# A change to a kernel

A Trainium2 kernel in raw Bass. Each change is traced through the code before it is run; then its result is given, and at the end why.

## The inputs

From the reference program:

~~~python
D_MODEL = 1024
BATCH = 1
SEQ = 256
DEPTH = 2
N_MIXERS = 2
HEAD_DIM = 64
N_HEADS = D_MODEL // HEAD_DIM
N_KV = 4
GQA = N_HEADS // N_KV
ROT_DIM = HEAD_DIM // 4
ROPE_THETA = 500000.0
NORM_EPS = 1e-6
Q_W = N_HEADS * HEAD_DIM
KV_W = N_KV * HEAD_DIM
CMP_LEN = 32
CMP_STRIDE = 16
CMP_HID = 4 * HEAD_DIM
SEL_BLOCK = 64
SEL_COUNT = 8
WINDOW = 256
NSA_Q_BLOCK = 32
NSA_IN = 2 * Q_W + 6 * KV_W + 3 * N_HEADS
MOBA_BLOCK = 256
MOBA_TOPK = 3
MOBA_Q_BLOCK = 8
MOBA_IN = 2 * Q_W + 2 * KV_W
N_A = (DEPTH + 1) // 2
N_B = DEPTH // 2
DEPTH_2 = 1
FFN_HIDDEN = 2816
FFN_RESIDUAL_WEIGHT = 0.5
MLA_HEADS = 8
MLA_NOPE_DIM = 64
MLA_ROPE_DIM = 32
MLA_V_DIM = 64
Q_LORA_RANK = 192
KV_LORA_RANK = 128
ROPE_THETA_2 = 10000.0
MAX_POS_OFFSET = 1024
FOX_HEADS = 8
FOX_HEAD_DIM = 64
FOX_WIDTH = FOX_HEADS * FOX_HEAD_DIM
FOX_BF_MIN = 1.0
FOX_BF_MAX = 6.0
MLA_WIDTH = MLA_HEADS * MLA_V_DIM
Q_BLOCK = 128
RMS_EPS = 1e-6
IN_WIDTH = sum(IN_SPLIT_SIZES)
_drawn_inputs = setup_inputs
def setup_inputs(seed=0):
    out = dict(first_inputs(seed))
    for name, value in second_inputs(seed + 1).items():
        if name != "x":
            out[name + "_2"] = value
    return out
def setup_inputs(seed=0):
    import zlib
    import numpy as np
    out = dict(_drawn_inputs(seed))
    spreads = {}
    factors = {'norm_g': 8.0,
     'ada_b': 5.153,
     'nsa_q_norm': 8.0,
     'nsa_k_norm': 8.0,
     'nsa_cmp_pe': 7.2,
     'nsa_cmp_b1': 8.0,
     'nsa_gate_b': 8.0,
     'moba_q_norm': 8.0,
     'moba_k_norm': 8.0,
     'ffn1_norm_2': 6.582,
     'mix_norm_2': 8.0,
     'mla_q_lat_norm_2': 8.0,
     'mla_kv_lat_norm_2': 22.754,
     'mla_q_nope_gain_2': 22.884,
     'mla_q_rope_gain_2': 27.446,
     'mla_k_nope_gain_2': 21.895,
     'mla_k_rope_gain_2': 32.736,
     'fox_q_gain_2': 8.0,
     'fox_k_gain_2': 8.0,
     'b_gate_2': 64.0,
     'ffn2_norm_2': 25.868}
    for name, (base, spread) in spreads.items():
        noise = np.random.default_rng([zlib.crc32(name.encode()), seed]).standard_normal(out[name].shape)
        drawn = base * np.exp(spread * noise) if base else spread * noise
        out[name] = __import__('jax').numpy.asarray(drawn.astype(out[name].dtype))
    for name, factor in factors.items():
        out[name] = (out[name] * factor).astype(out[name].dtype)
    return out
~~~

## The kernel

This version passes the check below. Parts that the changes do not touch are left out, as marked.

~~~python
import numpy as np
import concourse.bass as bass
from concourse import mybir
from concourse.alu_op_type import AluOpType as ALU
from contextlib import ExitStack
F32, F32R, I32 = mybir.dt.float32, mybir.dt.float32r, mybir.dt.int32
ACT = mybir.ActivationFunctionType
AX = mybir.AxisListType
P = 128
D = 1024
S = 256
TT = S // P
# ... lines 13 to 20 left out
CPAD = 32
# ... lines 22 to 28 left out
NEG, FLOOR = -1e30, -1e29
# ... lines 30 to 68 left out
    units, at = [], 0
# ... lines 70 to 74 left out
    at, out = 0, {}
# ... lines 76 to 79 left out
COLS, NCOLS = layout([("c", KT), ("norm0", KT), ("norm1", KT), ("ada0", 3 * KT), ("ada1", 3 * KT),
                      ("ffn1", KT), ("mix", KT), ("ffn2", KT), ("gate_mla", KT), ("gate_fox", KT),
# ... lines 82 to 89 left out
CONST, NCONST = layout([("ident", P), ("ones", P), ("causal", S), ("pair", P // 2), ("parity", 2),
                        ("cmp_mask", TT * CPAD), ("upto", P), ("freq", NANG), ("fox_scale", 1)])
def shape_constants():
# ... lines 93 to 96 left out
    put("causal", np.where(np.arange(S)[None, :] - P <= p, 0.0, NEG))
# ... lines 98 to 101 left out
    put("cmp_mask", np.where(ok, 0.0, NEG).reshape(P, -1))
    put("upto", p <= np.arange(P)[None, :])
# ... lines 104 to 117 left out
    def at(self, key=0):
        return self.sem, self.values[key] if self.counted else 0
# ... lines 120 to 124 left out
    def wait_ge(self, sem, value):
        if self.met.get(sem.name, 0) < value:
            self.eng.wait_ge(sem, value)
            self.met[sem.name] = value
class Rehearsal:
    def then_inc(self, sem, by):
        return self
    def wait_ge(self, sem, value):
        return self
# ... lines 134 to 138 left out
def program(nc, wts, cols_d, rows_d, const_d, pos_d, gate_bias_d, x_d, out_d):
# ... lines 140 to 147 left out
    with ctx:
        def sb(name, shape, dt=F32, on=ctx):
            return on.enter_context(nc.sbuf_tensor(name, shape, dt))
        signals = []
        def signal(name, by=1):
            signals.append(Signal(ctx.enter_context(nc.semaphore(name)), by))
            return signals[-1]
# ... lines 155 to 178 left out
        unit_r, minus_r, mask_r = (sb(n, [P, P], F32R) for n in ("unit_r", "minus_r", "mask_r"))
        col = lambda n: cols[:, COLS[n][0]:COLS[n][1]]
        row = lambda n: rows[:, ROWS[n][0]:ROWS[n][1]]
        con = lambda n: const[:, CONST[n][0]:CONST[n][1]]
        table = lambda z, t: z[:, t, :, :].rearrange("p a f -> p (a f)")
        bcast = lambda a, shape: a.to_broadcast(shape)
        ident, ones = con("ident"), con("ones")
# ... lines 186 to 195 left out
        mix = ExitStack()
        tokq = sb("tokq", [P, TT, 1024], on=mix)
        qs = sb("qs", [P, NH, S], F32R, on=mix)
        kh, kl = (sb(n, [P, NKV, 2, S], F32R, on=mix) for n in ("kh", "kl"))
        tokv = sb("tokv", [P, TT, 8, HD + 2], on=mix)
        zs = sb("zs", [P, 16, S], on=mix)
        soft_t = [sb(f"soft_t{i}", [P, 6 * P], on=mix) for i in range(2)]
        mx = sb("mx", [P, TT, NH, 2], F32R, on=mix)
        gate_row = sb("gate_row", [P, D], on=mix)
        gates = sb("gates", [P, TT, 3 * NH], on=mix)
        hid = sb("hid", [P, 2, 2, NKV, CPAD], on=mix)
        kc2 = sb("kc2", [P, 2, HD], on=mix)
        kc_hl = sb("kc_hl", [P, 2, P], F32R, on=mix)
        factors = sb("factors", [P, TT, 3, NH], on=mix)
        parts_of_o = sb("parts_of_o", [P, TT, 2, 3, HD], on=mix)
# ... lines 211 to 216 stand in the diff
        shifts = [sb(f"shifts{x_}", [P, 2, TT, P], F32R, on=mix) for x_ in range(2)]
        pc_t = zs[:, 8:8 + NKV, :]
        z_tok = zs[:, 0:8, :].rearrange("p (t k) s -> p t (k s)", t=TT)
        o_hi, o_lo = (qs[:, :, :].rearrange("p (k i) s -> p i k s", i=2)[:, i, :, :] for i in range(2))
        mix.close()
        ffn1 = ExitStack()
        ffn_a = {1: [sb(f"a1_{n}", [P, FT, S], F32R, on=ffn1) for n in ("hi", "lo")]}
        ffn_v = {1: [sb(f"act1_{n}", [P, 2, S], on=ffn1) for n in range(2)]}
        ffn_u = {1: [sb(f"up1_{n}", [P, 2, S], on=ffn1) for n in range(2)]}
        rs_row = {2: sb("rs_row2", [P, S], on=ffn1)}
        ffn1.close()
        mix2 = ExitStack()
        tokq2 = sb("tok2_q", [P, TT, MH * MQ], on=mix2)
        tokk2 = sb("tok2_k", [P, TT, MH * MQ], on=mix2)
# ... lines 231 to 252 left out
        fetched = [signal(f"w_raw{i}_in", 16) for i in range(NRAW)]
        eye_in, const_in, cols_in, pos_in, rows_in, x_in, bias0_in, bias1_in, out_stored = (
            signal(n, 16) for n in ("eye_in", "const_in", "cols_in", "pos_in", "rows_in", "x_in", "gate_bias0_in",
                                    "gate_bias1_in", "out_stored"))
        rounded, rested, streamed = (signal(n) for n in ("w_rounded", "w_rested", "w_streamed"))
        dve_step, act_step, pool_step = (signal(n) for n in ("dve_step", "act_step", "pool_step"))
        masks_done = signal("masks_done")
        filled, zeroed, cond_done, turns_reduced, cos_reduced, sin_done, cos_done, tables_done = (
            signal(n) for n in ("filled", "zeroed", "cond_done", "turns_reduced", "cos_reduced", "sin_done",
                                "cos_done", "tables_done"))
        ada_direct = signal("ada_direct")
        ada_scaled, ada_summed, ada_mac, ada_turned, ada_cols, ada_done, gate_row_done = (
            signal(n) for n in ("ada_scaled", "ada_summed", "ada_mac", "ada_turned", "ada_cols", "ada_done",
                                "gate_row_done"))
        x_scaled = signal("x_scaled")
        squared, norm_mean, norm_power, diag_done, x_turned, modulated, spread, h_rounded, h_rested = (
            signal(n) for n in ("squared", "norm_mean", "norm_power", "diag_done", "x_turned", "modulated",
                                "h_spread", "h_rounded", "h_rested"))
        hn_copied, hn_squared, hn_summed, hn_power, hn_scaled, hn_roped, heads_turned, heads_placed, mix_placed = (
            signal(n) for n in ("hn_copied", "hn_squared", "hn_summed", "hn_power", "hn_scaled", "hn_roped",
                                "heads_turned", "heads_placed", "mix_placed"))
        parity_even, parity_odd, tokens_paired, flat_done, cmp_used, gelu_done, cmp_down, kc_squared, kc_normed = (
            signal(n) for n in ("parity_even", "parity_odd", "tokens_paired", "flat_done", "cmp_used", "gelu_done",
                                "cmp_down", "kc_squared", "kc_normed"))
        kc_power, kc_doubled, kc_turned, kc_placed, vc_done, c_scored, c_masked, c_shifted, c_exped = (
            signal(n) for n in ("kc_power", "kc_doubled", "kc_turned", "kc_placed", "vc_done", "c_scored", "c_masked",
                                "c_shifted", "c_exped"))
        c_turned, pc_done, kc_rounded = signal("c_turned"), signal("pc_done"), signal("kc_rounded")
        gate_biased, gate_tanh, gates_turned, gates_done, z_tanh, z_done, v_done = (
            signal(n) for n in ("gate_biased", "gate_tanh", "gates_turned", "gates_done", "z_tanh", "z_done",
# ... lines 283 to 288 stand in the diff
            signal(n) for n in ("o_gated", "o_rounded", "o_rested", "o_evicted", "o_summed", "o_turned",
                                "heads_rounded"))
        y_gated, x_added, silu_done, act_done, a_rounded, a_rested = (
            signal(n) for n in ("y_gated", "x_added", "silu_done", "act_done", "a_rounded", "a_rested"))
        ffn_gated, ffn_upped, rs_spread, ffn_rowed = (
            signal(n) for n in ("ffn_gated", "ffn_upped", "rs_spread", "ffn_rowed"))
        lat_in, lat_squared, lat_power, lat_scaled, l_zeroed, half_b_done, kr_done, kr_spread = (
            signal(n) for n in ("lat_in", "lat_squared", "lat_power", "lat_scaled", "l_zeroed", "half_b_done",
                                "kr_done", "kr_spread"))
        f_folded, f_logged, f_done, f_summed, sums_done, lat_turned, lat_gained, l_rounded, l_rested = (
            signal(n) for n in ("f_folded", "f_logged", "f_done", "f_summed", "sums_done", "lat_turned", "lat_gained",
                                "l_rounded", "l_rested"))
        rs_headed, rs_rowed, g_scaled, fox_tail, g_tanh, mixed_fox, mixed_mla, mixed_sum, m_rounded, m_rested = (
            signal(n) for n in ("rs_headed", "rs_rowed", "g_scaled", "fox_tail", "g_tanh", "mixed_fox", "mixed_mla", "mixed_sum", "m_rounded", "m_rested"))
        heads = lambda z, tt, w: z[:, tt, 0:8 * w].rearrange("p (h d) -> p h d", d=w)
        kv = lambda tt, c0, n: tokk[:, tt, c0:c0 + n * HD].rearrange("p (h d) -> p h d", d=HD)
# ... lines 305 to 355 left out
        def turned_items(e_):
            return (banks[4 + e_][:, :].rearrange("p (a s) -> p a s", a=2),
                    banks[6][:, e_ * S:(e_ + 1) * S].rearrange("p (a s) -> p a s", a=2))
# ... lines 359 to 378 left out
        def tensor(e):
            w = Lane(e)
            def linear(name, pair, lhs, ready, tokens_out, free, k0=0, late=lambda k: [], between=None):
# ... lines 382 to 384 left out
                for j, u in enumerate(of[name]):
# ... lines 386 to 405 left out
                    for kk in range(0 if tokens_out else m):
                        for b in range(n // P):
# ... lines 408 to 410 left out
                            for i, (p, q) in enumerate(((0, 0), (0, 1), (1, 0))):
                                mm = e.matmul(o, ws[p], xs[q], start=(k + kk == 0 and i == 0 and b % 2 == 0),
                                              stop=(k + kk == kts - 1 and i == 2 and (b % 2 == 1 or b == n // P - 1)),
                                              skip_group_check=True)
# ... lines 415 to 426 left out
            def ada_columns(c, bank, free):
# ... lines 428 to 431 left out
                if n < 4:
                    for j in range(4):
                        mm = e.matmul(bank[:, j:j + 1], acc[:, j * P:(j + 1) * P], ones[:, 0:1],
                                      start=j == 0 and (c > 3 or not direct[c]), stop=j == 3, skip_group_check=True)
# ... lines 436 to 438 left out
            def ada_products(c, j, bank, free):
# ... lines 440 to 443 left out
                for kk in range(units[u][2]):
                    k = units[u][1] + kk
                    for b in range(4):
                        mm = e.matmul(bank[:, b:b + 1], raw[u % NRAW][:, kk * 512 + b * P:kk * 512 + (b + 1) * P],
                                      cond[:, k:k + 1], start=j == direct[c][0] and kk == 0 and b == 0, stop=False,
                                      skip_group_check=True)
# ... lines 450 to 468 left out
            def q_turns(name, p2, bank, free):
# ... lines 470 to 472 left out
                c0 = int(name[-1]) * 512 + p2 * 2 * P
                turn(bank, [((pp * TT + tt) * P, tokq[:, tt, c0 + pp * P:c0 + (pp + 1) * P])
# ... lines 475 to 481 left out
            def compress_up(i, bank, free):
                k = 0
                for u in of[f"cmp_w1_{i}"]:
# ... lines 485 to 489 left out
                    for kk in range(m):
                        for j in range(2):
                            mm = e.matmul(bank[:, j * P:j * P + NB], r[:, kk * 256 + j * P:kk * 256 + (j + 1) * P],
                                          flat[i][:, k + kk, :], start=(k + kk == 0 and j == 0),
                                          stop=(k + kk == CJ - 1 and j == 1), skip_group_check=True)
# ... lines 495 to 505 left out
            def compressed_scores(tt, banks_, free):
                for at in (heads_placed.at(("nsa_q1", 1)), kc_placed.at(), *free):
                    w.wait_ge(*at)
                for h in range(NH):
                    g, c0 = 2 * (h // 8) + h % 2, h % 8 * 2 * CPAD
                    mm = e.matmul(banks_[h // 8][:, c0:c0 + 2 * CPAD].rearrange("p (a n) -> p a n", a=2),
# ... lines 512 to 519 left out
            def maxima_scores(s, n, free):
                f = fillings[s][n]
                mask = bcast(mask_r[:, :].unsqueeze(1), [P, f["all"].shape[1], P])
# ... lines 523 to 526 left out
                if f["t"] == 0:
                    e.matmul(f["all"], unit_r[:, :], mask, start=True, stop=False, skip_group_check=True)
                for j, (o, q, k) in enumerate(f["items"]):
                    mm = e.matmul(o, q, k, start=f["t"] == 1 and j == 0, stop=f["t"] == 0 and j == len(f["items"]) - 1,
                                  skip_group_check=True)
                if f["t"] == 1:
                    mm = e.matmul(f["all"][:, :, P:S], unit_r[:, :], mask, start=False, stop=True,
                                  skip_group_check=True)
                mm.then_inc(*m_scored((s, n)))
            def filling_free(s, n, first):
                for m in range(n - 1, -1, -1):
                    if fillings[s][m]["bank"] == fillings[s][n]["bank"] and n not in first:
                        return m_reduced.at((s, m))
                return first[n]
            def turned_scores(s, i, x, free):
                it = slots[s][i]["items"][x]
                (ha, hb), (g, br) = it["heads"], it["keys"]
                oa, ob = turned_items(x)
                w.wait_ge(*(shift_done if i else shift_first).at((s, i, x)))
                for j, o in enumerate((oa, ob)):
                    for at in free[j]:
                        w.wait_ge(*at)
# ... lines 549 to 563 stand in the diff
                    for t in range(TT):
                        if x == 0:
                            for at in [o_evicted.at((s, i - 1, t))] if i else bank_free[1]:
                                w.wait_ge(*at)
                        for a, h in enumerate(it["heads"]):
                            o = ov[t][:, a, it["part"], 0:HD + 1]
                            mm = e.matmul(o, p[:, a * S + t * P:a * S + (t + 1) * P], v[0], start=True, stop=t == 0)
                            if t:
                                mm = e.matmul(o, p[:, 2 * S + a * P:2 * S + (a + 1) * P], v[1], start=False, stop=True)
                            if s == "nsa" and x == 1:
                                mm = e.matmul(ov[t][:, a, 0, 0:HD], pc_t[:, h // 2 % 4, t * P:(t + 1) * P],
                                              vc[:, group(h), :], start=True, stop=True)
                    mm.then_inc(*valued((s, i, x)))
                for i in range(n + 3):
                    if i < n:
                        turned_scores(s, i, 0, [[exped.at((s, i - 1, 0, 0))], [exped.at((s, i - 1, 1, 1))]] if i else
# ... lines 580 to 582 left out
                    if i < n:
                        turned_scores(s, i, 1, [[exped.at((s, i - 1, 1, 0))] if i else bank_free[0][2],
                                                [exped.at((s, i, 0, 1))]])
# ... lines 586 to 594 left out
            def attention(s, items, pt, qk_ready, v_ready, bank_free, o_free, hook):
                n = len(items)
                for i in range(n + 5):
                    hook(i, 0)
                    if i < n:
# ... lines 600 to 604 left out
                        e.matmul(bank[:, P:3 * P], it["q"](1), it["k"](S), start=True,
                                 stop=True).then_inc(*scored((s, i)))
# ... lines 607 to 615 left out
                    if 0 <= i - 5 < n:
# ... lines 617 to 622 left out
                        e.matmul(o, it["v"](0), p[:, 0:S], start=True, stop=False, skip_group_check=True)
                        e.matmul(o[:, P:S], it["v"](1), p[:, S:S + P], start=False, stop=True,
                                 skip_group_check=True).then_inc(*valued((s, j)))
# ... lines 626 to 648 left out
            for i in range(2):
# ... lines 650 to 653 left out
                w.wait_ge(*const_in.at())
                for g in range(NKV):
                    for tt in range(TT):
                        mm = e.matmul(banks[5 + i][:, g * P + tt * 64:g * P + (tt + 1) * 64],
                                      by_parity[:, tt, i * NKV + g, :, :].rearrange("p l d -> p (l d)"),
                                      con("pair"), start=True, stop=True)
# ... lines 660 to 706 left out
            outs = [linear("nsa_out1", 2, (o_hi, o_lo), o_two("nsa"), True, [exped.at(("nsa", 7, 1, 1))])]
# ... lines 708 to 723 left out
            def nsa_hook(i):
# ... lines 725 to 736 left out
                if i in (8, 10):
                    ada_columns(4 + i // 2, banks[6], ada_cols.at(8) if i == 10 else exped.at(("nsa", 7, 1, 1)))
# ... lines 739 to 784 left out
            def moba_hook(i):
# ... lines 786 to 789 left out
                if i == 4:
                    ada_columns(11, banks[6], exped.at(("moba", 3, 1, 1)))
# ... lines 792 to 798 left out
            plain_turns(2, (0, 1), "moba", [exped.at(("moba", 3, 0, 1)), exped.at(("moba", 3, 1, 1))])
            next(outs2[1])
            next(outs2[1])
            def feed_forward(f, i, p0, stage, free, up_free, row_free):
# ... lines 803 to 805 left out
                for n in range(FT // 2):
                    for j in linear(f"ffn{f}_up{n}", (p0 + n) % 2, (h_hi, h_lo), h_of(i), False,
# ... lines 808 to 810 left out
                        if j == 2 and n == 0:
                            for at in (diag_done.at((i, 1)), row_free, const_in.at()):
# ... lines 813 to 828 left out
            for j in linear("fox_q", 1, (h_hi, h_lo), h_of(3), True, [x_added.at(("ffn1", 1, 1))]):
                if j == 3:
                    w.wait_ge(*const_in.at())
# ... lines 832 to 834 left out
                    e.matmul(b[:, 0:FH], con("upto"), decay[:, 0, 0, :], start=True, stop=True)
                    e.matmul(b[:, FH:2 * FH], con("ones"), decay[:, 0, 0, :], start=True, stop=False)
                    e.matmul(b[:, FH:2 * FH], con("upto"), decay[:, 0, 1, :], start=False, stop=True)
# ... lines 838 to 840 left out
            for j in linear("fox_k", 0, (h_hi, h_lo), h_of(3), True, [lat_in.at(1)]):
                if j == 1:
                    for i, (c0, n, _) in enumerate(lat_cols):
# ... lines 844 to 847 left out
                        turn(b, [(tt * P, lat[:, tt, c0:c0 + n]) for tt in range(TT)]).then_inc(*lat_turned(i))
# ... lines 849 to 874 left out
            def branch_fox():
                for j in range(2):
                    yield from linear(f"br_fox{j}", j, (o2_hi, o2_lo), o_of("mix"), False, [g_scaled.at((2 + j, 1))],
# ... lines 878 to 889 left out
            def mix_hook(i, step):
# ... lines 891 to 894 left out
                if step == 2 and 5 <= i < 13:
                    mla_turns((i + 1) // 2 * 2 - 6, i % 2 == 0, p_copied.at(("mix", i - 4)))
                if step == 2 and 16 < i < 21:
                    next(fox_steps, None)
            attention("mix", mix_items, prob2_t,
# ... lines 900 to 903 left out
                      lambda j: o_rested.at(("mix", 4 + j // 2 - 1 if j < 10 else j // 2 - 5)) if j > 1 else
# ... lines 905 to 907 left out
            for j in range(2):
                whole(linear(f"br_mla{j}", j, (o2_hi, o2_lo), o_of("mix"), False, [mixed_fox.at(2 * j + 1)]))
            residual("mix", ["mix_out0", "mix_out1"], 0, (h_hi, h_lo),
                     lambda k: [m_rounded.at(k // 2), m_rested.at(k // 2)],
                     [[mixed_mla.at(1)], [mixed_mla.at(3)]], 4, [masked.at(("mix", 14)), masked.at(("mix", 15))])
            feed_forward(2, 4, 0, "mix", [None, None, p_copied.at(("mix", 15))],
                         [[x_added.at(("mix", 0, 1))], [x_added.at(("mix", 1, 1))]], o_rested.at(("mix", 3)))
        def scalar(e):
# ... lines 916 to 1023 left out
                    w.wait_ge(*dve_free_tmp(name))
                e.activation(v[:, :], pairs[pair][i][:, :], ACT.Tanh, scale=0.5).then_inc(*z_tanh((name, i)))
            def dve_free_tmp(name):
                return {"nsa_z0": h_rested.at((0, KT - 1)), "nsa_z1": z_done.at(("nsa_z0", 1)),
                        "moba_z0": h_rested.at((1, KT - 1, 1)), "moba_z1": z_done.at(("moba_z0", 1))}[name]
            def first_shifts(s):
                for x_, it in enumerate(slots[s][0]["items"]):
                    w.wait_ge(*m_reduced.at(last_filling(s, it["heads"][1])))
                    for a, h in enumerate(it["heads"]):
                        for t in range(TT):
                            last = copy(shifts[x_][:, a, t, :], ident, scale=mx_read[:, t, h, it["mx"]:it["mx"] + 1])
                    last.then_inc(*shift_first((s, 0, x_)))
            def pair_attention(s, hook):
                n = len(slots[s])
                for i in range(n + 3):
                    for x in range(2 if i < n else 0):
                        if i:
                            w.wait_ge(*valued.at((s, i - 1, x)))
                        w.wait_ge(*scored.at((s, i, x, 0)))
                        e.activation(soft_t[x][:, 0:2 * S], banks[4 + x][:, :], ACT.Exp,
                                     scale=HD ** -0.5).then_inc(*exped((s, i, x, 0)))
                        w.wait_ge(*scored.at((s, i, x, 1)))
                        e.activation(soft_t[x][:, 2 * S:3 * S], banks[6][:, x * S:(x + 1) * S], ACT.Exp,
                                     scale=HD ** -0.5).then_inc(*exped((s, i, x, 1)))
                    hook(i, 0)
                    pr = slots[s][i - 2]["close"] if 0 <= i - 2 < n else None
                    if pr is not None:
                        w.wait_ge(*(o_gated if s == "nsa" else o_turned).at((s, pr)))
                        src = gated[:, :, :] if s == "nsa" else banks[0][:, :].rearrange("p (k s) -> p k s", k=2)
                        copy(o_hi[:, 2 * pr:2 * pr + 2, :], src).then_inc(*o_rounded((s, pr)))
                    hook(i, 1)
            def attention(s, items, sm, pt, hook):
                n = len(items)
                for i in range(n + 6):
                    hook(i, 0)
                    if 0 <= i - 6 < n and items[i - 6]["close"] is not None:
                        pr = items[i - 6]["close"]
                        w.wait_ge(*valued.at((s, i - 6)))
                        for here, o in zip(HALVES, o_half):
                            copy(o2_hi[here, pr, :], o).then_inc(*o_rounded((s, pr)))
# ... lines 1064 to 1070 left out
                    if 0 <= i - 1 < n:
# ... lines 1072 to 1075 left out
                        for t, (c0, c1) in enumerate(((0, P), (P, 3 * P))):
                            e.activation(m[:, c0:c1], m[:, c0:c1], ACT.Exp, bias=ng[:, t:t + 1], scale=it["scale"],
                                         accum_out=su[:, t:t + 1]).then_inc(*exped((s, j, t)))
# ... lines 1079 to 1105 left out
            w.wait_ge(*const_in.at())
            copy(unit_r[:, :], ident)
            copy(minus_r[:, :], ones, scale=-1.0)
            copy(mask_r[:, :], con("causal")[:, P:S]).then_inc(*masks_done())
            for tt in range(TT):
                w.wait_ge(*streamed.at((of["nsa_kcvc"][-1], tt)))
                w.wait_ge(*parity_even.at(tt))
                copy(by_parity[:, tt, :, 1, :], by_head(pairs[0][tt][:, :], HD),
                     scale=con("parity")[:, 1:2]).then_inc(*parity_odd(tt))
# ... lines 1115 to 1290 left out
            def feed_forward(f, i, p0):
# ... lines 1292 to 1311 left out
                residual(f"ffn{f}", [f"ffn{f}_down0", f"ffn{f}_down1"], i + 1, squared.at((2, 1, 1)) if f == 1 else None,
                         col("mix") if f == 1 else None)
            feed_forward(1, 2, 1)
            for j, u in enumerate(of["mix_lat"]):
                rounds(u)
                if j == 0:
                    norm_rounds(3, (2, 3), col("mix"))
# ... lines 1319 to 1323 left out
            for tt in range(TT):
                w.wait_ge(*lat_in.at(tt))
                for j, (c0, n) in enumerate(parts):
                    e.activation(squares[:, tt, c0:c0 + n], lat[:, tt, c0:c0 + n], ACT.Square, scale=n ** -0.5,
# ... lines 1328 to 1387 left out
            def mix_hook(i, step):
                if step == 0 and 6 <= i < 14:
# ... lines 1390 to 1392 left out
                    else:
                        mix_places("mla_q", q2_t, MQ, h, banks[6], col("mla_q"), scored.at(("mix", h + 1)))
# ... lines 1395 to 1401 left out
            attention("mix", mix_items, soft2, prob2_t, mix_hook)
# ... lines 1403 to 1411 left out
            residual("mix", ["mix_out0", "mix_out1"], 4, hn_summed.at(("mla_kn", 1)), col("ffn2"))
            feed_forward(2, 4, 0)
        def vector(e):
# ... lines 1415 to 1429 left out
            def norm_means(i):
# ... lines 1431 to 1433 left out
                e.scalar_tensor_tensor(norm_ms[i], halves[i][:, 0:TT], EPS, halves[i][:, TT:2 * TT], ALU.add,
                                       ALU.add).then_inc(*norm_mean(i))
# ... lines 1436 to 1438 left out
            def norm_diag(i):
                w.wait_ge(*const_in.at())
# ... lines 1441 to 1464 left out
            def head_scales(name, copied=False, *after):
# ... lines 1466 to 1475 left out
                for tt in range(TT):
                    for p, (h0, n, _, dst) in enumerate(h["parts"]):
                        src = dst(tt) if copied else by_head(h["pair"][tt][:, h0 * d:(h0 + n) * d], d)
                        rr = h["rs"][:, tt * h["heads"] + h0:tt * h["heads"] + h0 + n].unsqueeze(2)
                        e.tensor_tensor(dst(tt), src, bcast(rr, [P, n, d]),
                                        ALU.mult).then_inc(*hn_scaled((name, tt, p)))
            def mac_chunk(c, *js):
                for j in js or range(4):
# ... lines 1484 to 1486 left out
                    for kk in range(units[u][2]):
# ... lines 1488 to 1493 left out
                        else:
                            w.wait_ge(*ada_mac.at((c, k - 1)))
                            e.scalar_tensor_tensor(acc, src, cond[:, k:k + 1], acc, ALU.mult,
                                                   ALU.add).then_inc(*ada_mac((c, k)))
            def ada_column(c, bank):
# ... lines 1499 to 1501 left out
                if n < 4:
                    e.tensor_tensor(ada[:, i, 4 * n:4 * n + 4], bank[:, 0:4], col(f"ada{i}")[:, 4 * n:4 * n + 4],
                                    ALU.add).then_inc(*ada_cols(c))
                    if n > 1:
                        w.wait_ge(*ada_cols.at(c))
                        e.scalar_tensor_tensor(ada[:, i, 4 * n:4 * n + 4], ada[:, i, 4 * n:4 * n + 4], 1.0,
                                               col(f"norm{i}")[:, 4 * n - KT:4 * n - KT + 4],
                                               ALU.add, ALU.mult).then_inc(*ada_done((i, n - 2)))
                else:
                    j = n - 4
                    w.wait_ge(*(bias1_in if i else bias0_in).at())
                    e.tensor_tensor(gate_row[:, j * 512:(j + 1) * 512], bank[:, :],
                                    gate_row[:, j * 512:(j + 1) * 512], ALU.add).then_inc(*gate_row_done(c))
            def z_products(name, j, pair, i):
# ... lines 1516 to 1520 left out
                e.scalar_tensor_tensor(dst, tmp[i][:, :], 1.0,
                                       pairs[pair][i][:, :], ALU.add, ALU.mult).then_inc(*z_done((name, i)))
            def residual(s, names, p0, scale, *after, norm=None):
                for at in after:
                    w.wait_ge(*at)
                for j, name in enumerate(names):
# ... lines 1527 to 1530 left out
                    for tt in range(TT):
                        o, b = x[:, tt, j * 512:(j + 1) * 512], pairs[p0[j]][tt]
                        w.wait_ge(*streamed.at((of[name][-1], tt)))
                        if scale is None:
# ... lines 1535 to 1539 left out
                            e.tensor_tensor(o, o, tmp[tt][:, :], ALU.add).then_inc(*x_added((s, j, tt)))
                        else:
                            e.scalar_tensor_tensor(o, b[:, :], scale, o, ALU.mult,
                                                   ALU.add).then_inc(*x_added((s, j, tt)))
# ... lines 1544 to 1548 left out
            def pair_attention(s, hook):
                n, ov = len(slots[s]), values_of(s)
                def evict(i):
                    h = slots[s][i]["items"][0]["heads"][0]
                    w.wait_ge(*valued.at((s, i, 1)))
                    if s == "nsa":
# ... lines 1555 to 1565 left out
                        for t in range(TT):
                            last = e.tensor_tensor(parts_of_o[:, t, :, :, :], ov[t][:, :, :, 0:HD],
                                                   bcast(f[t].unsqueeze(3), [P, 2, 3, HD]), ALU.mult)
                            last.then_inc(*o_evicted((s, i), (s, i, t)))
                        w.wait_ge(*o_evicted.at((s, i)))
                        for t in range(TT):
                            e.reduce_sum(otok[:, t, :].rearrange("p (h d) -> p h d", d=HD)[:, h:h + 3:2, :],
                                         parts_of_o[:, t, :, :, :].rearrange("p a b d -> p a d b"),
                                         AX.X).then_inc(*o_summed((s, i)))
                    else:
                        for t in range(TT):
                            step(e.reciprocal(pair_factors[:, t, :, :], ov[t][:, :, :, HD]))
                        stepped()
                        for t in range(TT):
                            last = e.tensor_tensor(
# ... lines 1581 to 1586 stand in the diff
                    w.wait_ge(*m_reduced.at(last_filling(s, hb)))
                    w.wait_ge(*scored.at((s, i - 1, x_, 1)))
                    e.tensor_tensor(shifts[x_][:, :, :, :], bcast(ident.unsqueeze(1).unsqueeze(1), [P, 2, TT, P]),
                                    bcast(mx_read[:, :, ha:hb + 1:2, m].rearrange("p t a -> p a t").unsqueeze(3),
# ... lines 1591 to 1598 stand in the diff
                        gate = slots[s][i - 1]["close"]
                        if s == "moba":
                            o = otok[:, :, gate * S:(gate + 1) * S]
                            w.wait_ge(*o_evicted.at((s, i - 1)))
                            w.wait_ge(*z_done.at((f"{s}_z{gate // 2}", 1)))
                            e.scalar_tensor_tensor(o, o, 0.5, z_tok[:, :, gate * S:(gate + 1) * S], ALU.mult,
                                                   ALU.mult).then_inc(*o_gated((s, gate)))
                    if pr is not None and s == "nsa":
                        w.wait_ge(*o_turned.at((s, pr)))
                        if pr:
                            w.wait_ge(*o_rested.at((s, pr - 1)))
                        e.scalar_tensor_tensor(gated[:, :, :], banks[0][:, :].rearrange("p (k s) -> p k s", k=2), 0.5,
                                               zs[:, 2 * pr:2 * pr + 2, :], ALU.mult, ALU.mult).then_inc(*o_gated((s, pr)))
                    hook(i, 0)
                    if pr is not None:
# ... lines 1614 to 1618 left out
            def attention(s, items, sm, hook):
                n, mask = len(items), con("causal")
                w.wait_ge(*const_in.at())
                for i in range(n + 6):
# ... lines 1623 to 1628 left out
                    if 0 <= i - 1 < n:
# ... lines 1630 to 1632 left out
                        w.wait_ge(*scored.at((s, j)))
                        if j > 3:
                            w.wait_ge(*p_turned.at((s, j - 4)))
                        step(e.tensor_tensor_reduce(m[:, 0:P], bank[:, 0:P], mask[:, P:S], 1.0, -3e38, ALU.add,
                                                    ALU.max, mx[:, 0:1]))
                        e.tensor_tensor_reduce(m[:, P:3 * P], bank[:, P:3 * P], mask, 1.0, -3e38, ALU.add, ALU.max,
                                               mx[:, 1:2]).then_inc(*masked((s, j)))
                    if 0 <= i - 2 < n:
                        _, _, su, rc = items[i - 2]["st"]
                        w.wait_ge(*exped.at((s, i - 2, 1)))
# ... lines 1643 to 1670 left out
            def rotation_angles():
                w.wait_ge(*pos_in.at())
                w.wait_ge(*const_in.at())
                step(e.tensor_copy(ang[:, :], pos[:, :]))
                stepped()
                step(e.tensor_tensor(ang[:, :], ang[:, :], con("freq"), ALU.mult))
# ... lines 1677 to 1679 left out
                step(e.tensor_scalar(turns[:, :], turns[:, :], ROUND, None, ALU.add))
                stepped()
                step(e.tensor_scalar(turns[:, :], turns[:, :], -ROUND, None, ALU.add))
                for part in PI_PARTS:
                    stepped()
                    step(e.scalar_tensor_tensor(ang[:, :], turns[:, :], -part, ang[:, :], ALU.mult, ALU.add))
                stepped()
                step(e.tensor_scalar(cos_t[:, :], ang[:, :], TWO_PI / 4, None, ALU.add))
# ... lines 1688 to 1690 left out
                step(e.tensor_tensor(cos_t[:, :], cos_t[:, :], turns[:, :], ALU.add))
# ... lines 1692 to 1694 left out
            def rotation_tables():
# ... lines 1696 to 1705 left out
                for name, (n, cos_g, sin_g) in turn_of.items():
                    cs, sn = (cs2, sn2) if n == MR else (cs1, sn1)
                    for i in range(2):
                        for src, dst, j in ((cs, cos_g, i), (sn, sin_g, 1 - i)):
                            g = row(name)[:, j * (n // 2):(j + 1) * (n // 2)].unsqueeze(1)
                            last = e.tensor_tensor(dst[:, :, i, :], src[:, 0:TT, i, :], bcast(g, [P, TT, n // 2]),
# ... lines 1712 to 1714 left out
                e.tensor_tensor(fox_q_gain, col("fox_q"), con("fox_scale"), ALU.mult).then_inc(*tables_done(1))
# ... lines 1716 to 1739 left out
            w.wait_ge(*const_in.at())
            for tt in range(TT):
                w.wait_ge(*streamed.at((of["nsa_kcvc"][-1], tt)))
                e.tensor_scalar(by_parity[:, tt, :, 0, :], by_head(pairs[0][tt][:, :], HD), con("parity")[:, 0:1], None,
                                ALU.mult).then_inc(*parity_even(tt))
            for j, u in enumerate(of["nsa_kskw"]):
                rests(u)
                if j == 3:
                    for i in range(2):
# ... lines 1749 to 1753 left out
                        e.tensor_tensor(flat[i].rearrange("p j (g n) -> p j g n", g=NKV), window,
                                        bcast(col(f"pe{i}").unsqueeze(2).unsqueeze(3), [P, CJ, NKV, NCMP]),
                                        ALU.add).then_inc(*flat_done(i))
# ... lines 1757 to 1780 left out
            for j, u in enumerate(of["cmp_w1_1"]):
                rests(u)
                if j == 0:
# ... lines 1784 to 1786 left out
                    e.tensor_scalar(gate_lin[:, :], banks[3][:, 0:S], col("gate_b"), None,
                                    ALU.add).then_inc(*gate_biased())
# ... lines 1789 to 1796 left out
            for j, u in enumerate(of["nsa_vsvw"]):
# ... lines 1798 to 1802 left out
                if j == 2:
                    w.wait_ge(*gates_turned.at())
                    e.tensor_scalar(gates[:, :, :], banks[4][:, 0:S].rearrange("p (t c) -> p t c", t=TT)[:, :, 0:3 * NH],
                                    1.0, 0.5, ALU.add, ALU.mult).then_inc(*gates_done())
            def compressed_shift(tt):
                sv = by_head(scr[:, tt, 0:512], CPAD)
                mask = con("cmp_mask")[:, tt * CPAD:(tt + 1) * CPAD].unsqueeze(1)
                w.wait_ge(*c_scored.at(tt))
                w.wait_ge(*tokens_paired.at(1))
                for m in range(2):
                    for i in range(2):
# ... lines 1814 to 1817 left out
                        other = sv[:, hs, :] if m else bcast(mask, [P, 8, CPAD])
                        last = e.tensor_tensor(sv[:, hs, :], b, other, ALU.add)
# ... lines 1820 to 1828 left out
                e.tensor_tensor(sv, sv, bcast(c_mx[tt].unsqueeze(2), [P, NH, CPAD]),
# ... lines 1830 to 1842 left out
                w.wait_ge(*gates_done.at())
                step(e.tensor_tensor(factors[:, tt, 0, :], su, gates[:, tt, 0:NH], ALU.mult))
            for j, u in enumerate(of["nsa_z0"]):
                rests(u, 4)
                if j == 0:
                    q_rests("nsa_q1", "nsa_q", 1, banks[7])
                maxima("nsa", 3 * j, 3 * j + 1, 3 * j + 2)
            for j, u in enumerate(of["nsa_z1"]):
                rests(u, 4)
                if j == 0:
                    z_products("nsa_z0", 0, 0, 0)
                    z_products("nsa_z0", 0, 0, 1)
                if j < 3:
                    maxima("nsa", 12 + 2 * j, 13 + 2 * j)
                if j < 2:
# ... lines 1858 to 1863 stand in the diff
                    compressed_factors(1)
                    z_products("nsa_z1", 1, 1, 0)
                    z_products("nsa_z1", 1, 1, 1)
                if step_ == 1 and i == 2:
                    ada_column(5, banks[0])
                if step_ == 1 and i in (1, 2, 3):
                    maxima("nsa", *range(16 + 2 * i, 18 + 2 * i))
                if step_ == 1 and i == 8:
                    rests(of["nsa_out1"][0], 0)
                if step_ == 1 and i in (4, 6, 8, 10):
                    ada_column(4 + i // 2, banks[6 if i > 6 else 0])
                if step_ == 1 and i in (3, 5, 7):
                    rests(of["nsa_out0"][i // 2 - 1], 0)
                if step_ == 1 and i == 8:
                    rests(of["nsa_out1"][1], 0)
# ... lines 1879 to 1887 left out
            def half_added(j, tt):
                o = x[:, tt, j * 512:(j + 1) * 512]
                w.wait_ge(*y_gated.at(("nsa", j, tt)))
                e.tensor_tensor(o, o, tmp[tt][:, :], ALU.add).then_inc(*x_added(("nsa", j, tt)))
            def tile_mean(t):
                for j in range(2):
                    w.wait_ge(*squared.at((1, t, j)))
                e.scalar_tensor_tensor(norm_ms[1][:, t:t + 1], halves[1][:, t:t + 1], EPS,
                                       halves[1][:, TT + t:TT + t + 1], ALU.add, ALU.add).then_inc(*norm_mean((1, t)))
            def tile_modulate(t, kp):
# ... lines 1898 to 1902 left out
                for kk in range(2):
                    k, o = 2 * kp + kk, kp % 2 * S + kk * P
                    mod = e.tensor_scalar(tmp[t][:, o:o + P], bank[:, at + kk * P:at + (kk + 1) * P],
                                          ada[:, 1, KT + k:KT + k + 1], ada[:, 1, k:k + 1], ALU.mult, ALU.add)
# ... lines 1907 to 1993 left out
            def feed_forward(f, i, p0):
                a_hi, a_lo = ffn_a[f]
                def scaled(n):
                    banks_, row_ = pairs[(p0 + n) % 2], bcast(rs_row[i][:, :].unsqueeze(1), [P, 2, S])
# ... lines 1998 to 2032 left out
                residual(f"ffn{f}", [f"ffn{f}_down0", f"ffn{f}_down1"], ((p0 + 1) % 2, p0), 0.5,
                         norm=(3, col("mix")) if f == 1 else None)
# ... lines 2035 to 2039 left out
            for j, u in enumerate(of["mix_lat"]):
                rests(u)
                if j == 0:
                    norm_rests(3, col("mix"), range(KT // 2, KT))
# ... lines 2044 to 2046 left out
            for j, u in enumerate(of["fox_q"]):
                rests(u)
                if j == 0:
                    w.wait_ge(*lat_in.at(1))
                    w.wait_ge(*rows_in.at())
                    step(e.tensor_tensor(f, lat[:, :, LAT - FH:LAT], bcast(row("fox_bf").unsqueeze(1), [P, TT, FH]),
                                         ALU.add))
# ... lines 2054 to 2057 left out
                if j == 2:
# ... lines 2059 to 2061 left out
                    for tt in range(TT):
                        for p, (c0, n) in enumerate(parts):
                            e.tensor_scalar(lat[:, tt, c0:c0 + n], lat[:, tt, c0:c0 + n],
# ... lines 2065 to 2108 left out
            def fox_mixes(j):
                for i in range(2):
# ... lines 2111 to 2114 left out
                    e.scalar_tensor_tensor(mixed[:, k:k + 2, :], gate2[:, 8 + k:10 + k, :], 1.0,
                                           pairs[j][i][:, :].rearrange("p (k s) -> p k s", k=2), ALU.add,
                                           ALU.mult).then_inc(*mixed_fox(2 * j + i))
            def gate_scales(j):
                for i in range(2):
# ... lines 2120 to 2122 left out
                    e.tensor_tensor(gate2[:, k:k + 2, :], pairs[j % 2][i][:, :].rearrange("p (k s) -> p k s", k=2),
                                    bcast(rs_row[3][:, :].unsqueeze(1), [P, 2, S]), ALU.mult).then_inc(*g_scaled((j, i)))
# ... lines 2125 to 2135 left out
            attention("mix", mix_items, soft2, mix_hook)
# ... lines 2137 to 2143 left out
            for j in range(2):
# ... lines 2145 to 2149 left out
                for i in range(2):
# ... lines 2151 to 2156 left out
                    e.scalar_tensor_tensor(v, gate2[:, k:k + 2, :], 1.0,
                                           pairs[j][i][:, :].rearrange("p (k s) -> p k s", k=2), ALU.add,
# ... lines 2159 to 2161 left out
                    e.tensor_tensor(v, v, mixed[:, k:k + 2, :], ALU.add).then_inc(*mixed_sum(2 * j + i))
            rests(of["mix_out0"][2], 0)
            split_sums(1)
            residual("mix", ["mix_out0", "mix_out1"], (0, 1), 1.0, norm=(4, col("ffn2")))
            feed_forward(2, 4, 0)
        def gpsimd(e):
# ... lines 2168 to 2172 left out
            def rope(v, cs, sn, n, dim, done, key, *after):
                half = dim // 2
                a1, a2 = (z[:, 0:n * dim].rearrange("p (h d) -> p h d", d=dim) for z in rope_tmp)
                s = lambda z, a, b: bcast(z[:, a:b].unsqueeze(1), [P, n, b - a])
# ... lines 2177 to 2184 left out
                e.tensor_tensor(v, a1, a2, ALU.add).then_inc(*done(key))
                w.wait_ge(*done.at(key))
            def power(out, ms, done, *after):
                for at in after:
                    w.wait_ge(*at)
                step(e.tensor_scalar(ms, ms, EPS, None, ALU.add))
# ... lines 2191 to 2204 left out
            def sum_chunk(c, j):
                u = of[f"ada{c // 6}_{c % 6}"][j]
                acc = ada_acc[c % 2][:, :]
                for kk in range(units[u][2]):
# ... lines 2209 to 2212 left out
                    if k:
                        e.tensor_tensor(acc, acc, raw[u % NRAW][:, kk * 512:(kk + 1) * 512],
                                        ALU.add).then_inc(*ada_summed((c, k)))
# ... lines 2216 to 2254 left out
            for tt in range(TT):
                k1 = lat[:, tt, QL + KVL:QL + KVL + MR].unsqueeze(1)
                w.wait_ge(*lat_scaled.at((1, 2)))
                w.wait_ge(*rows_in.at())
                step(e.tensor_tensor(k1, k1, row("mla_kr").unsqueeze(1), ALU.mult))
                rope(k1, table(cs2, tt), table(sn2, tt), 1, MR, kr_done, tt)
            def fox_tails(name, src, one, sums):
                for tt in range(TT):
                    v, cu = heads(src, tt, FK), decay[:, 2, tt, :].unsqueeze(2)
# ... lines 2264 to 2278 left out
            for tt in range(TT):
                k1 = lat[:, tt, QL + KVL:QL + KVL + MR].unsqueeze(1)
                w.wait_ge(*kr_done.at(tt))
                w.wait_ge(*heads_turned.at(("fox_k", 6)))
                e.tensor_copy(heads(tokk2, tt, MQ)[:, :, MN:MQ],
                              bcast(k1, [P, MH, MR])).then_inc(*kr_spread(tt))
            head_ropes("mla_qr")
            norm(4)
        def sync(e):
# ... lines 2288 to 2311 left out
            e.dma_start(const[:, 2 * P:NCONST], const_d[:, 2 * P:NCONST]).then_inc(*const_in())
# ... lines 2313 to 2391 left out
    for name, k, m, n, _, _, at in units:
# ... lines 2393 to 2395 left out
def packed_columns(a):
# ... lines 2397 to 2407 left out
    put("mix", by(a["mix_norm_2"][0]))
# ... lines 2409 to 2438 left out
    at = np.arange(NKV)[:, None] * CPAD + np.arange(NCMP)[None, :]
# ... lines 2440 to 2456 left out
~~~

## The check

Each version is built for the chip and then run in the instruction-level simulator with its race detector on. The run must end, and the outputs must be finite and agree with the reference within bounds. A version can fail by a data race, a semaphore race, a deadlock, NaN or inf, wrong values, a read of memory that it has not written, or a refusal by the build. The simulator fills memory that was never written with NaN and refuses most reads of bytes that still belong to an earlier tile. The race detector takes semaphore waits and drains, with what follows from them, as order. Queue order serves between TensorE's matmuls and transposes, except in the row-tile case below; on another engine it does not order a compute instruction's write after an earlier compute instruction's read, whatever the distance. It also counts as data races, when nothing orders them, two engines on one PSUM bank and 32-partition quadrant, reads included; two matmuls from different row tiles of one tiling mode into one bank and quadrant; and two Pool instructions in which different Q7 cores both read or both write the same 16 partitions, the cores being counted from each operand's start partition. A wait on an engine's compute instruction covers its earlier compute instructions. Most reads of SBUF or PSUM bytes last written under another tensor's name are refused, padding included.

## Change 1, to the kernel above

~~~diff
--- before.py
+++ after.py
@@ -211,6 +211,7 @@
         vc = sb("vc", [P, NKV, HD], on=mix)
         gated = sb("gated", [P, 2, S], on=mix)
         gate_lin = gated[:, 0, :]
+        keep = sb("keep", [P, P], on=mix)
         keys = ExitStack()
         tokk = sb("tokk", [P, TT, 512], on=keys)
         keys.close()
@@ -283,6 +284,7 @@
                                 "v_done"))
         m_scored, m_reduced, shift_done, shift_first = (
             signal(n) for n in ("m_scored", "m_reduced", "shift_done", "shift_first"))
+        kept, keep_made = signal("kept"), signal("keep_made")
         scored, masked, shifted, exped, divided, p_turned, p_copied, valued = (
             signal(n) for n in ("scored", "masked", "shifted", "exped", "divided", "p_turned", "p_copied", "valued"))
         o_gated, o_rounded, o_rested, o_evicted, o_summed, o_turned, heads_rounded = (
@@ -549,15 +551,13 @@
                     for m, k in enumerate((kh, kl)):
                         e.matmul(o, k[:, g, br, j * P:(j + 1) * P], qs[:, ha:hb + 1:2, j * P:S], start=m == 0, stop=False,
                                  skip_group_check=True)
-                    e.matmul(o[:, :, 0:P], mask_r[:, :], bcast(unit_r[:, :].unsqueeze(1), [P, 2, P]), start=False,
-                             stop=False, skip_group_check=True)
                     e.matmul(o, minus_r[:, :], shifts[x][:, :, j:TT, :].rearrange("p a t q -> p a (t q)"), start=False,
                              stop=True, skip_group_check=True).then_inc(*scored((s, i, x, j)))
             def pair_attention(s, v_ready, bank_free, hook):
                 n, ov = len(slots[s]), values_of(s)
                 def values(i, x):
                     it, p = slots[s][i]["items"][x], soft_t[x]
-                    w.wait_ge(*exped.at((s, i, x, 1)))
+                    w.wait_ge(*kept.at((s, i, x, 1)))
                     for at in v_ready[:2 if s == "nsa" and x == 0 else None]:
                         w.wait_ge(*at)
                     v = [tokv[:, j, it["v"], 0:HD + 1] for j in range(TT)]
@@ -1581,6 +1581,12 @@
                                 otok[:, t, h * HD:(h + 4) * HD].rearrange("p (a b d) -> p a b d", a=2, b=2),
                                 ov[t][:, :, :, 0:HD], bcast(pair_factors[:, t, :, :].unsqueeze(3), [P, 2, 2, HD]), ALU.mult)
                             last.then_inc(*o_evicted((s, i), (s, i, t)))
+                def keeps(i, x_):
+                    allowed = bcast(keep[:, :].unsqueeze(1), [P, 2, P])
+                    for j, c0, n in ((0, 0, 2 * S), (1, 2 * S, S)):
+                        diagonal = soft_t[x_][:, c0:c0 + n].rearrange("p (a q) -> p a q", a=2)[:, :, 0:P]
+                        w.wait_ge(*exped.at((s, i, x_, j)))
+                        e.tensor_tensor(diagonal, diagonal, allowed, ALU.min).then_inc(*kept((s, i, x_, j)))
                 def shift(i, x_):
                     it = slots[s][i]["items"][x_]
                     (ha, hb), m = it["heads"], it["mx"]
@@ -1591,8 +1597,12 @@
                                           [P, 2, TT, P]), ALU.mult).then_inc(*shift_done((s, i, x_)))
                 for i in range(n + 3):
                     pr = slots[s][i - 2]["close"] if 0 <= i - 2 < n else None
+                    if i < n:
+                        keeps(i, 0)
                     if 0 < i <= n:
                         evict(i - 1)
+                    if i < n:
+                        keeps(i, 1)
                     for x_ in range(2 if i + 1 < n else 0):
                         shift(i + 1, x_)
                     if 0 < i <= n:
@@ -1858,6 +1868,9 @@
                     compressed_shift(j)
                 if j == 3:
                     ada_column(4, banks[0])
+                    w.wait_ge(*const_in.at())
+                    e.tensor_scalar(keep[:, :], con("upto"), 3e38, None, ALU.mult).then_inc(*keep_made())
+                    w.wait_ge(*keep_made.at())
             def nsa_hook(i, step_):
                 if step_ == 1 and i == 0:
                     compressed_factors(0)
~~~

### Trace

1. The hunks, in order.
- Allocation: `keep`, [P, P] F32, 512 bytes per partition, on `mix` after `gated` and before `keys`.
- Signals: `kept` and `keep_made`, two more semaphores.
- TensorE `turned_scores`: the matmul of `mask_r` against `unit_r` into `o[:, :, 0:P]` goes.
- TensorE `values`: the wait moves from `exped` (s,i,x,1) to `kept` (s,i,x,1).
- VectorE `keeps(i, x_)`: two in-place `min` operations on `soft_t[x_]`, each behind `exped`.
- VectorE loop: `keeps(i, 0)` before `evict(i - 1)`, `keeps(i, 1)` after it.
- VectorE at `nsa_z1`, j == 3: `keep = upto * 3e38`, then a wait on `keep_made`.

2. Space and overlap. `mix` up to `gated` adds up to 8192 + 16384 + 16384 + 4224 + 16384 + 6144 + 256 + 4096 + 384 + 2048 + 512 + 1024 + 384 + 3072 + 1024 + 2048 = 82560 bytes, taking NH = 16. So `keep` stands at relative 82560 to 83072. `tokk` (4096 bytes) and the two `shifts` (2048 each) both move by 512 and still cover each other exactly. `ffn1`, with FT = 22, needs about 54 KB and ends below them. The rest of `mix2` is not printed. Its tensors belong to a phase that follows ffn1, so any overlap with `keep` comes long after the last moba `keeps`. The full SBUF total cannot be formed; growth is 512 bytes.

3. Is `keep` written before it is read? `con("upto")` is read after `const_in`. `keep_made()` and `keep_made.at()` use one key. The write stands before the nsa attention, and the VectorE waits for its own completion, as the Trainium skill's VectorE page demands for a same-engine read after write. 3e38 fits fp32, and 0 * 3e38 is 0. This read is closed.

4. Is the mask the right way round? The removed product gives out[m, n] = sum over k of mask_r[k, m] * unit_r[k, n] = mask_r[n, m]. `causal[:, P:S]` is 0 where column - P <= p, so out is 0 where key m <= query n, else -1e30. `upto` is `p <= arange(P)`: key p <= query f. The orientation agrees, with partitions as keys in both.

5. Are the columns right? For j = 0, `soft_t[:, 0:512]` split a=2 gives q=256, and `[:, :, 0:P]` is queries 0 to 127 of both heads: key block 0's diagonal. For j = 1, columns 512 to 767 split a=2 give q=128: key block 1 against queries 128 to 255. `values` reads p[a*256 + t*128] and p[512 + a*128], the same layout. Shapes are [P, 2, P] on all three operands. Both inputs are fp32 in SBUF, start partition 0, so the quadrant rule is met.

6. Accumulation after the removal. The group still starts with m == 0 and closes at the `minus_r` matmul, which carries `scored`. The removed matmul carried no wait of its own. `mask_r` and `unit_r` remain in use in `maxima_scores`, so the maxima still run over allowed keys only.

7. Soft buffer order. Slot 0: exp writes `soft_t[0]`, `exped` (0,0,0) and (0,0,1) release the two mins, `kept` (0,0,1) releases the values matmuls. The mins touch only bytes whose exp has been waited for. Slot 1: exp waits `valued` (0, x), which follows `kept` (0,x,1), which covers the earlier min. So both the matmul read and the VectorE write precede the new exp. Slot 7 works alike. For moba slot 0, the nsa mins lie before nsa `valued`, so whatever orders the old matmul reads also orders them. Later `exped.at(("nsa",7,1,1))` waits protect PSUM banks, which the mins never touch.

8. Can `keeps(i, 0)` before `evict(i - 1)` lock? It needs exp (i,0), hence `scored` (i,0,*) and `valued` (i-1,0). Scores (i,0) need `shift_done` (i,0), issued in VectorE trip i-1, and exps of slot i-1. `values(i-1, 0)` needs `kept` (i-1,0,1) from trip i-1 and `o_evicted` (i-2, t), also from trip i-1. Nothing printed needs `evict(i - 1)`. The eviction itself already needs `valued` (i-1,1).

9. Can `keeps(i, 1)` lock? Scores (i,1) wait exps (i-1,1,0) and (i,0,1). Exp (i,1) waits `valued` (i-1,1), which the eviction just waited for. The old `shift(i+1, 1)` already required `scored` (i,1,1), and through it exp (i,0,1). The new demand is the exp itself. At i = 0, `first_shifts` needs only maxima that slot 0's scores needed before. In the last trip, i = 7, `keeps` runs without shifts, and `evict(7)` follows in trip 8. Some TensorE hook lines and ScalarE hooks are left out; the visible ScalarE wait behind the exps of trip i-1 is, in nsa, for slot i-3's `o_gated`, issued in VectorE trip i-1, and in moba for slot i-3's `o_turned`, from TensorE. No cycle appears.

10. Values of the unmasked exp. The shift is the maximum of allowed scores, so forbidden pairs may lie far above it. With q and k gains scaled by 8, if their bases are near 1, vectors of 64 elements have norm near 64, and dots have spread near 4096 / 8 = 512, or 64 after HD ** -0.5. Query 0 has one allowed key and 127 forbidden keys in its diagonal block. Differences above 88 are then nearly certain, and exp gives +inf in `soft_t`.

11. Does that inf travel? `min(+inf, 0)` is 0, where a product would have made NaN. Finite forbidden values also become 0. Allowed values near 1 pass below 3e38. The denominator comes from the ones column of `tokv` in the same values matmul, after the min, and no `accum_out` is taken in pair attention. So the arithmetic downstream is exact and finite. What remains is whether a transient inf in SBUF is itself rejected; the Trainium skill does not say.

12. Semaphore use. `kept` has one incrementing engine, in order (i,0,0), (i,0,1), (i,1,0), (i,1,1), so its counts are monotone. `exped` gains only waiters.

13. Weighing. Order, layout, orientation and initialisation all close. The riskiest new access is the in-place min on `soft_t`, closed by `w.wait_ge(*exped.at((s, i, x_, j)))` before it and `w.wait_ge(*kept.at((s, i, x, 1)))` after it. The remaining danger is the transient overflow, reported as inf on the way; next, a cycle through an unseen hook. The forecast is a pass, with that overflow as the chief doubt.

Verdict before the run: it passes the check (chance of passing: 62 in 100).

### Result

The version produced NaN or inf.

~~~text
NonfiniteError: dt.float32@bank4_set:[[512, 128], [1, 512]]_acted has 65 nonfinite elements, 0.09918212890625%
~~~

## Trying a fix

Step 10 found it. `bank4` is `banks[4]`, read by the slot item 0 exp over its [128, 512]; 65 of 65536 elements, 0.0992 percent, came out nonfinite. The simulator rejects them at the activation, before `keeps` runs, so the min must precede the exp.

~~~diff
--- before.py
+++ after.py
@@ -558,5 +558,5 @@
                 def values(i, x):
                     it, p = slots[s][i]["items"][x], soft_t[x]
-                    w.wait_ge(*kept.at((s, i, x, 1)))
+                    w.wait_ge(*exped.at((s, i, x, 1)))
                     for at in v_ready[:2 if s == "nsa" and x == 0 else None]:
                         w.wait_ge(*at)
@@ -1040,8 +1040,8 @@
                         if i:
                             w.wait_ge(*valued.at((s, i - 1, x)))
-                        w.wait_ge(*scored.at((s, i, x, 0)))
+                        w.wait_ge(*kept.at((s, i, x, 0)))
                         e.activation(soft_t[x][:, 0:2 * S], banks[4 + x][:, :], ACT.Exp,
                                      scale=HD ** -0.5).then_inc(*exped((s, i, x, 0)))
-                        w.wait_ge(*scored.at((s, i, x, 1)))
+                        w.wait_ge(*kept.at((s, i, x, 1)))
                         e.activation(soft_t[x][:, 2 * S:3 * S], banks[6][:, x * S:(x + 1) * S], ACT.Exp,
                                      scale=HD ** -0.5).then_inc(*exped((s, i, x, 1)))
@@ -1584,7 +1584,7 @@
                 def keeps(i, x_):
                     allowed = bcast(keep[:, :].unsqueeze(1), [P, 2, P])
-                    for j, c0, n in ((0, 0, 2 * S), (1, 2 * S, S)):
-                        diagonal = soft_t[x_][:, c0:c0 + n].rearrange("p (a q) -> p a q", a=2)[:, :, 0:P]
-                        w.wait_ge(*exped.at((s, i, x_, j)))
+                    for j, o in enumerate(turned_items(x_)):
+                        diagonal = o[:, :, 0:P]
+                        w.wait_ge(*scored.at((s, i, x_, j)))
                         e.tensor_tensor(diagonal, diagonal, allowed, ALU.min).then_inc(*kept((s, i, x_, j)))
                 def shift(i, x_):
@@ -1870,5 +1870,5 @@
                     ada_column(4, banks[0])
                     w.wait_ge(*const_in.at())
-                    e.tensor_scalar(keep[:, :], con("upto"), 3e38, None, ALU.mult).then_inc(*keep_made())
+                    e.tensor_scalar(keep[:, :], con("upto"), -2 * NEG, NEG, ALU.mult, ALU.add).then_inc(*keep_made())
                     w.wait_ge(*keep_made.at())
             def nsa_hook(i, step_):
~~~

The min now lowers forbidden scores to -1e30 in PSUM, so their exp is 0; allowed scores stay below 1e30. The chain is `scored`, `kept`, `exped`, and bank reuse already waits for `exped`, which keeps the shared bank 6 serial. The exp now depends on the VectorE reaching `keeps`; `keeps(i, 0)` before the eviction avoids a printed cycle. A left-out hook waiting the other way is the main risk, and looks unlikely. Chance of passing: 84 in 100.

The patched version passed the check.

The pass confirms that no inf remains with the mask applied in PSUM; it was not run on a chip. The patch cures the fault. It gives up the post-exp min: each exponential now waits for `kept`. "The min must precede the exp" is too strong: the old mask matmul, or any other cap on the forbidden scores before the exp, would also do. "Avoids a printed cycle" is a guess, since the calls of `values` are left out. The message names only `bank4`; the patch also covers the exponentials that read `banks[5]` and `banks[6]`, whose diagonal scores the change had left unmasked as well.

## Why change 1 failed

The rule is that whatever feeds an exponential has to be kept below its overflow point where the check rejects inf on the way; a later clamp cannot undo an inf that the run has already rejected. In fp32, exp overflows above about 88.7. The check lists "NaN or inf" as a failure. Before the change, the `mask_r` matmul put -1e30 on forbidden scores.

By the code's arithmetic a chip would likely be unharmed by the failing version, if VectorE's min(+inf, 0) is 0 as step 11 takes it, because the min comes before `values` reads; that is not run.

The trace in hindsight. Step 11 left open whether a transient inf is itself rejected. The check says that the outputs must be finite and then lists "NaN or inf" among the failures without limiting it to outputs. That does not settle the question in so many words, but it weighs against the version. Step 13 ranked an overflow that step 10 called nearly certain below a pass, and should have forecast NaN or inf.

Step 10's size is not refuted by the count. The diagonal blocks of one such bank hold 2 * 8,128 = 16,256 forbidden elements, and 65 is 0.4% of them. The shift is a maximum over more allowed keys with each later query, so overflows should gather at the first few queries, and a small share is compatible with a spread near 64. The norms rested on gains "near 1" before the factor 8, which are not printed, so the size stays an estimate.

The byte sum of 82,560, the mask orientation and the column layout recount correctly. The patched version relies on the same orientation and on the same diagonal columns, now taken in PSUM.

To carry over. When a causal mask moves from before an exponential to after it while the shift stays the maximum over allowed keys, the shift no longer limits the forbidden scores, so ask whether they can lie far enough above it for exp to overflow. If they can, a check that rejects inf on the way fails there, even if a later min would clear it.
